# A change to a kernel

A Trainium2 kernel in raw Bass. Each change is traced through the code before it is run; then its result is given, and at the end why.

## The inputs

From the reference program:

~~~python
D_MODEL = 1024
BATCH = 1
SEQ = 512
DEPTH = 1
S5_GROUP = 16
S5_WIDTH = D_MODEL // 2
S5_GROUPS = S5_WIDTH // S5_GROUP
S5_STATE = 64
S5_DT_MIN = 0.001
S5_DT_MAX = 0.1
GLA_HEADS = 4
GLA_VAL_WIDTH = D_MODEL // 2
GLA_DV = GLA_VAL_WIDTH // GLA_HEADS
GLA_DK = GLA_DV // 2
GLA_KEY_WIDTH = GLA_HEADS * GLA_DK
GLA_GATE_RANK = 16
GLA_TAU = 16.0
GLA_CHUNK = 64
D_FF = ((8 * D_MODEL // 3 + 255) // 256) * 256
EPS = 1e-6
IN_SIZES = (S5_WIDTH, GLA_KEY_WIDTH, GLA_KEY_WIDTH, GLA_VAL_WIDTH, GLA_VAL_WIDTH,
            GLA_GATE_RANK, D_MODEL, D_MODEL)
IN_COLS = sum(IN_SIZES)
_first_inputs = first_inputs
_narrow_inputs = first_inputs
LRU_WIDTH = D_MODEL * 5 // 4
LRU_HEADS = 10
LRU_HEAD_DIM = LRU_WIDTH // LRU_HEADS
LRU_C = 8.0
LRU_CONV = 4
POOL_WIDTH = D_MODEL
POOL_WINDOWS = (2, 4, 8, 16)
POOL_GROUPS = len(POOL_WINDOWS)
POOL_GROUP_DIM = POOL_WIDTH // POOL_GROUPS
N_BRANCHES = 2
IN_WIDTH = LRU_WIDTH + POOL_WIDTH + N_BRANCHES * D_MODEL
FFN_CONV = 3
def setup_inputs(seed=0):
    out = dict(first_inputs(seed))
    for name, value in second_inputs(seed + 1).items():
        if name != "x":
            out[name + "_2"] = value
    return out
def setup_inputs(seed=0):
    import zlib
    import numpy as np
    out = dict(_drawn_inputs(seed))
    spreads = {}
    factors = {'s5_glu_b': 3.228,
     'g_mix_2': 8.0,
     'w_in_2': 8.0,
     'b_gate_2': 64.0,
     'conv_a_w_2': 64.0,
     'conv_a_b_2': 64.0,
     'wa_f_2': 64.0,
     'ba_f_2': 64.0,
     'wx_f_2': 64.0,
     'bx_f_2': 64.0,
     'lam_f_2': 64.0,
     'wa_b_2': 64.0,
     'ba_b_2': 64.0,
     'wx_b_2': 64.0,
     'bx_b_2': 64.0,
     'lam_b_2': 64.0,
     'w_pool_2': 8.0,
     'b_pool_2': 64.0,
     'pool_scale_2': 8.0,
     'p_a_2': 64.0,
     'p_b_2': 8.0,
     'w_out_2': 8.0,
     'g_ffn_2': 8.0,
     'w_up_2': 8.0,
     'conv_f_w_2': 8.0,
     'conv_f_b_2': 64.0,
     'w_down_2': 8.0}
    for name, (base, spread) in spreads.items():
        noise = np.random.default_rng([zlib.crc32(name.encode()), seed]).standard_normal(out[name].shape)
        drawn = base * np.exp(spread * noise) if base else spread * noise
        out[name] = __import__('jax').numpy.asarray(drawn.astype(out[name].dtype))
    for name, factor in factors.items():
        out[name] = (out[name] * factor).astype(out[name].dtype)
    return out
~~~

## The kernel

This version passes the check below. Parts that the changes do not touch are left out, as marked.

~~~python
import numpy as np
import concourse.bass as bass
from concourse import mybir
from contextlib import ExitStack
F32 = mybir.dt.float32
F32R = mybir.dt.float32r
U32 = mybir.dt.uint32
ALU = mybir.AluOpType
ACT = mybir.ActivationFunctionType
P = 128
S = 512
D = 1024
KD = D // P
FF = 2816
EPS = 1e-6
HALVES = (12, 10)
assert sum(HALVES) * P == FF
UNIT = 2048
# ... lines 19 to 30 left out
DV, DK, CHUNK = 128, 64, 64
# ... lines 32 to 42 left out
EDGE = max(WINDOWS) // 2
# ... lines 44 to 49 left out
    at = HEAD_FIRST + int(HEAD_EVERY * h)
    return M2["wp"][0] + 1 + at // KD, at % KD
class Tally:
    def __init__(self, sem):
        self.sem, self.base, self.local, self.turn, self.per = sem, 0, 0, None, 0
    def step(self, by=1):
        self.local += by
        return self.value()
# ... lines 58 to 61 left out
def rolled(eng, turns, body, tallies):
    before = [t.base + t.local for t in tallies]
    body(0)
    for t, b in zip(tallies, before):
        t.base, t.local = t.base + t.local, 0
        t.per = t.base - b
    with eng.Fori(1, turns) as it:
        for t in tallies:
            t.turn = it
        body(it)
    for t in tallies:
        assert t.local == t.per
        t.base, t.local, t.turn = t.base + (turns - 1) * t.per, 0, None
def rolled_on(eng, start, end, body, tallies):
    before = [t.base + t.local for t in tallies]
# ... lines 77 to 91 left out
    at, out = 0, {}
    for name, width in names_widths:
# ... lines 94 to 105 left out
def build(nc, A, out):
    ctx = ExitStack()
    with ctx:
        def sem(name):
            return ctx.enter_context(nc.semaphore(name))
# ... lines 111 to 118 left out
        ident = put("ident", [P, P])
        ones = put("ones", [P, P])
        acc = put("acc", [P, S])
        sq = put("sq", [P, S])
        squares = put("squares", [P, 2, S], at=top[0] - 2 * 4 * S)
        diag = put("diag", [P, 4, P])
        ut = put("ut", [P, 2, S])
        nstat = put("nstat", [P, 16])
        inv_late = put("inv_late", [P, S], at=top[0])
# ... lines 128 to 131 left out
        whi = [put(f"whi{i}", [P, UNIT], F32R) for i in range(2)]
        wlo = [put(f"wlo{i}", [P, UNIT], F32R) for i in range(2)]
# ... lines 134 to 141 left out
        hhi = put("hhi", [P, max(HALVES), S], F32R)
        hlo = put("hlo", [P, max(HALVES), S], F32R)
# ... lines 144 to 209 left out
        wg = [diag, put("wg1", [P, 4, P], at=at_kb(42))]
# ... lines 211 to 222 left out
        bank = [ctx.enter_context(nc.psum_tensor(f"bank{i}", [P, S], F32)) for i in range(4)]
        xb_all = ctx.enter_context(nc.psum_tensor("xb", [P, 4, S], F32))
        DB = [bank[0:2], bank[2:4]]
        XB = [xb_all[:, i, :] for i in range(4)]
# ... lines 227 to 238 left out
        w_lo = sem("w_lo")
        pe_done = sem("pe_done")
        evac = [sem("evac0"), sem("evac1")]
# ... lines 242 to 244 left out
        acc_ready = sem("acc_ready")
        sums_out = sem("sums_out")
        rt_ready = sem("rt_ready")
        rs_ready = sem("rs_ready")
        diag_ready = sem("diag_ready")
        spread = sem("spread")
        u_ready = sem("u_ready")
        dve_step = sem("dve_step")
        pool_step = sem("pool_step")
# ... lines 254 to 259 stand in the diff
        sines = sem("sines")
        trig_ready = sem("trig_ready")
        trig_out = sem("trig_out")
        row_in = sem("row_in")
        row_exp = sem("row_exp")
        row_ready = sem("row_ready")
# ... lines 266 to 332 left out
        def pool_banks(nb):
            return XB[0:2], XB[2:4], DB[(nb + M2["wp"][0]) % 2], XB[0:2]
        ffn_widths = sum(([UNIT] * t + [t * P] * KD for t in HALVES), [])
        widths = ffn_widths + [D] + 16 * [UNIT] + 10 * [4 * 2 * P] + 4 * [UNIT] + ffn_widths \
# ... lines 337 to 339 left out
        def _(sp):
            def load(nb, it, src, width):
                if not (isinstance(it, int) and nb + 2 * it < 2):
                    sp.wait_ge(w_lo, nb - 1 + 2 * it)
                sp.dma_start(raw[nb % 2][:, 0:width], src).then_inc(raw_landed[nb % 2], 16)
            def ffn(nb, up, down):
                m0 = 0
                for h, tiles in enumerate(HALVES):
                    def up_turn(it):
                        for j in range(2):
                            load(nb + j, it, up[m0 + j + 2 * it], UNIT)
                    def down_turn(it):
                        for j in range(2):
                            load(nb + j, it, down[h][j + 2 * it], tiles * P)
                    rolled(sp, tiles // 2, up_turn, [])
                    nb += tiles
                    rolled(sp, KD // 2, down_turn, [])
                    nb += KD
                    m0 += tiles
            def trig_to_dram():
                sp.wait_ge(trig_ready, 4)
                for m in range(4):
                    at = 2 * STEP5 * P
                    js = slice(4 * m, 4 * m + 4)
# ... lines 364 to 404 left out
            def mixer1(nb):
# ... lines 406 to 409 left out
                def table(m):
                    sp.dma_start(tab[m][:, :], tab_kept[m]).then_inc(tab_in[m], 16)
                    for i in range(4):
                        rows = slice(F5 * i, F5 * (i + 1))
# ... lines 414 to 454 left out
            def first_loads(src):
                sp.dma_start(vec[:, 0:KD], A["vec"][:, 0:KD]).then_inc(vec_first, 16)
                for q in range(4):
                    cols = slice(q * S, (q + 1) * S)
# ... lines 459 to 465 left out
                sp.dma_start(lam_row[:, :, :], A["lam_rows"]).then_inc(row_in, 16)
            ffn1(A["up1"], (A["down1a"], A["down1b"]))
            mixer1(FFN_UNITS)
            nb = FFN_UNITS + M1_UNITS
            ffn(nb, A["up2"], (A["down2a"], A["down2b"]))
# ... lines 471 to 479 stand in the diff
            steps = Tally(pool_step)
            def then(ins):
# ... lines 482 to 491 stand in the diff
                    pool.memset(kw5[m][:, :, :], 0.0).then_inc(kw_zero, 1)
                for _ in range(1 + PAIRS):
                    inverse_root()
            def mixer2():
                inverse_root(8)
# ... lines 497 to 517 left out
            pool.memset(ones[:, :], 1.0)
            pool.memset(nstat[:, 8:16], -0.5)
            then(pool.memset(ident[:, :], 0.0))
            pool.affine_select(out=ident[:, :], in_=ident[:, :], compare_op=ALU.not_equal, fill=1.0, base=0,
                               pattern=[[-1, P]], channel_multiplier=1).then_inc(const_made, 1)
            pool.wait_ge(const_made, 1)
            inverse_root()
            mixer1()
# ... lines 526 to 532 stand in the diff
                s = nb % 2
                act.wait_ge(raw_landed[s], 16 * (nb // 2 + s) + 16 * it)
                if not (isinstance(it, int) and nb + 2 * it < 2):
                    act.wait_ge(pe_done, nb - 1 + 2 * it)
                act.activation(whi[s][:, 0:width], raw[s][:, 0:width], ACT.Copy).then_inc(w_hi, 1)
            steps = Tally(act_step)
            def then(ins):
                ins.then_inc(act_step, 1)
                act.wait_ge(act_step, steps.step())
# ... lines 542 to 567 left out
            def keep_taps():
                act.wait_ge(taps_done, 1)
                act.activation(taps[:, :, :], XB[2], ACT.Copy).then_inc(taps_kept_in, 1)
            def mixer1(nb):
                widths = [D] + 16 * [UNIT] + 10 * [4 * 2 * P] + 4 * [UNIT]
                def bank_of(i, m):
                    return DB[(nb + i) % 2][m][:, :]
                def log_gate():
                    for m in range(2):
                        act.wait_ge(z_neg, m + 1)
                        b = VECS["gla_a_up_b"] + m
                        last = act.activation(lt[:, m, :], XB[m][:, :], ACT.Abs, bias=vec[:, b:b + 1])
                    then(last)
                    then(act.activation(lt[:, :, :], lt[:, :, :], ACT.Exp, scale=-1.0))
                    act.activation(lt[:, :, :], lt[:, :, :], ACT.Ln, bias=ones[:, 0:1]).then_inc(ln_out, 1)
# ... lines 583 to 590 left out
                def keep_kend():
                    act.wait_ge(kend_out, 1)
                    for half in range(2):
                        act.activation(kend_t[:, 2 * half:2 * half + 2, :, :], XB[half][:, :], ACT.Copy)\
                            .then_inc(kend_in, 1)
                def keep_o(p):
# ... lines 597 to 599 left out
                    act.activation(ut[:, 0, :], XB[3][:, :], ACT.Copy)
                    act.activation(ut[:, 1, :], XB[3][:, :], ACT.Square).then_inc(o_kept, 1)
# ... lines 602 to 609 left out
                def gelu_z(m):
                    act.wait_ge(y5_out, m + 1)
                    act.activation(z_f[:, m, :].rearrange("p (c s) -> p s c", s=STEP5),
                                   XB[2].rearrange("p (s c) -> p s c", s=STEP5), ACT.Gelu_apprx_tanh)\
# ... lines 614 to 645 left out
            def mixer2(nb):
# ... lines 647 to 654 left out
                def lru_functions(h):
# ... lines 656 to 661 left out
                    for d in range(2):
                        for n, (name, dst) in enumerate((("ba", ut[:, d, :]), ("bx", lru_i[:, q, d, :]))):
                            c = VECS[name + "_" + "fb"[d] + "_2"] + h
                            last = act.activation(dst, XB[2 * d + n][:, :], ACT.Sigmoid, bias=vec[:, c:c + 1])
# ... lines 666 to 692 left out
            def gate_tile(nb, func):
                s = nb % 2
                act.wait_ge(gate_in, n_gates.step())
                act.activation(sil[:, s, :], cva[:, s, :], func).then_inc(act_tile, 1)
            def ffn(nb, func):
                for h, tiles in enumerate(HALVES):
                    def up_turn(it):
                        alone = isinstance(it, int)
                        for j in range(2):
                            high(nb + j, it, UNIT)
                            if not (alone and it == 0):
                                gate_tile(nb + j, func)
                    def down_turn(it):
                        for j in range(2):
                            high(nb + j, it, tiles * P)
                            if isinstance(it, int) and it == 0:
                                gate_tile(nb - 2 + j, func)
                    up_turn(0)
                    rolled_on(act, 1, tiles // 2, up_turn, [n_gates])
                    nb += tiles
                    rolled(act, KD // 2, down_turn, [])
                    nb += KD
# ... lines 715 to 732 left out
            def first_high():
# ... lines 734 to 737 left out
                for k in range(KD):
# ... lines 739 to 741 left out
                    if k % 2 == 0:
                        q = k // 2
                        cols = slice(q * S, (q + 1) * S)
                        act.wait_ge(piece_in[q], 16)
                        act.activation(whi[0][:, cols], raw[0][:, cols], ACT.Copy)\
# ... lines 747 to 755 left out
            ffn(nb, ACT.Silu)
            mixer2(nb + FFN_UNITS)
            nb += FFN_UNITS + M2_UNITS
            ffn(nb, ACT.Gelu_apprx_tanh)
        @block.tensor
        def _(pe):
            def product(dst, w, cols, hi, lo, first, last):
                wh, wl = w[0][:, cols], w[1][:, cols]
                pe.matmul(dst, wh, hi, start=first, stop=False)
                pe.matmul(dst, wh, lo, start=False, stop=False)
                return pe.matmul(dst, wl, hi, start=False, stop=last)
            def unit(nb, it, K, M, hi, lo, ready=None, between={}, pieces=False):
                s = nb % 2
                if not pieces:
                    pe.wait_ge(w_lo, nb + 1 + 2 * it)
                if not (isinstance(it, int) and nb + 2 * it < 2):
                    pe.wait_ge(evac[s], nb // 2 + it)
                for k in range(K):
# ... lines 774 to 777 left out
                    if pieces and k % 2 == 0:
                        pe.wait_ge(*((piece_lo, k // 2 + 1) if k < KD - 2 else (w_lo, 1)))
                    for m in range(M):
                        at = (k * M + m) * P
                        last = product(DB[s][m][:, :], (whi[s], wlo[s]), slice(at, at + P),
                                       hi[:, k, :], lo[:, k, :], k == 0, k == K - 1)
                last.then_inc(pe_done, 1)
            nacc = Tally(acc_ready)
            ndiag = Tally(diag_ready)
            def sum_squares(accs=(acc,)):
                pe.wait_ge(acc_ready, nacc.step())
                for n, a in enumerate(accs):
                    for c in range(4):
                        last = pe.matmul(XB[0][:, 4 * n + c:4 * n + c + 1], a[:, c * P:(c + 1) * P],
                                         ones[:, 0:1], start=True, stop=True)
                last.then_inc(sums_out, 1)
            def spread_roots(to=1):
                pe.wait_ge(diag_ready, ndiag.step())
                for c in range(4):
                    last = pe.matmul(XB[to][:, c * P:(c + 1) * P], ones[:, :], diag[:, c, :],
                                     start=True, stop=True)
                last.then_inc(spread, 1)
            rooted = {7: [sum_squares]}, {3: [spread_roots]}
            rooted_first = {}, {2: [sum_squares], 5: [spread_roots]}
# ... lines 802 to 805 left out
            def build_taps():
                pe.wait_ge(read_ready, STEP5 + 1)
                for j in range(T5):
                    m, rows = j // 4, slice(F5 * (j % 4), F5 * (j % 4 + 1))
                    for part in range(2):
# ... lines 811 to 817 stand in the diff
                        for j in range(2):
                            unit(nb + j, it, KD, 2, uhi, ulo,
                                 u_tile if alone and j == 0 and h == 0 else None,
                                 rooted[j] if alone and h == 0 else {}, alone and nb + j == 0)
                    def down_turn(it):
                        alone = isinstance(it, int)
                        for j in range(2):
                            unit(nb + j, it, tiles, 1, hhi, hlo,
                                 (lambda k: pe.wait_ge(h_ready, hs[0] + k + 1)) if alone and j == 0 else None,
# ... lines 827 to 833 stand in the diff
            def mixer1(nb):
                def a_up():
                    pe.wait_ge(aup_in, 16)
                    pe.wait_ge(evac[nb % 2], nb // 2 + 1)
                    for m in range(2):
                        last = pe.matmul(XB[m][:, :], aup[:, m * P:(m + 1) * P], alow[:, :], start=True, stop=True)
                    last.then_inc(aup_out, 1)
                def v_unit(i, side):
                    s = (nb + i) % 2
                    pe.wait_ge(w_lo, nb + i + 1)
                    pe.wait_ge(evac[s], (nb + i) // 2)
                    for t in range(PAIRS):
                        dst = DB[s][t // 2][:, (t % 2) * 2 * P:(t % 2 + 1) * 2 * P]
                        tok = slice(t * P, (t + 1) * P)
                        for k in range(KD):
# ... lines 849 to 851 left out
                            cols = slice(k * 2 * P, (k + 1) * 2 * P)
                            pe.matmul(dst, uhi[:, k, tok], whi[s][:, cols], start=k == 0, stop=False)
                            pe.matmul(dst, uhi[:, k, tok], wlo[s][:, cols], start=False, stop=False)
                            last = pe.matmul(dst, ulo[:, k, tok], whi[s][:, cols], start=False, stop=k == KD - 1)
                    last.then_inc(pe_done, 1)
                def turn_kend():
                    pe.wait_ge(gla_in, 1)
                    for p in range(PAIRS):
                        for g in range(2):
                            at = ((p % 2) * 2 + g) * P
                            last = pe.transpose(XB[p // 2][:, at:at + P], k_f[:, g, p * P:(p + 1) * P], ident[:, :])
                    last.then_inc(kend_out, 1)
                def head(h):
                    return h // 2, slice(DK * (h % 2), DK * (h % 2) + DK)
                def q_of(h):
                    return eq if h % 2 else q_f
                def scores(p):
# ... lines 869 to 873 left out
                    tok = slice(p * P, (p + 1) * P)
                    for h in range(4):
                        g, rows = head(h)
                        last = pe.matmul(XB[2][:, h * P:(h + 1) * P], ek[:, g, tok], q_of(h)[:, g, tok],
                                         start=True, stop=True)
                    last.then_inc(scores_out, 1)
                def state_steps(p):
# ... lines 881 to 883 left out
                    for c in range(2):
                        rows_t = slice(c * CHUNK, (c + 1) * CHUNK)
                        for h in range(4):
                            g, rows = head(h)
                            last = pe.matmul(XB[c][rows, g * P:(g + 1) * P],
# ... lines 889 to 891 left out
                def outputs(p):
# ... lines 893 to 896 left out
                    for h in range(4):
                        g, rows = head(h)
                        pe.matmul(XB[3][:, h * P:(h + 1) * P], v_t[:, p, h * DV:(h + 1) * DV],
                                  s_t[:, p % 2, h, :], start=True, stop=False)
                        for c in range(2):
                            at = h * P + c * CHUNK
                            tok = slice(p * P + c * CHUNK, p * P + (c + 1) * CHUNK)
                            last = pe.matmul(XB[3][:, at:at + CHUNK], st[:, g, 2 * p + c, :],
                                             q_of(h)[:, g, tok], start=False, stop=c == 1)
                    last.then_inc(o_out, 1)
                def o_sums(p):
                    pe.wait_ge(o_kept, p + 1)
                    for h in range(4):
                        last = pe.matmul(XB[0][:, h:h + 1], ut[:, 1, h * P:(h + 1) * P], ones[:, 0:1],
                                         start=True, stop=True)
                    last.then_inc(sums_out, 1)
                def o_spread(p):
                    pe.wait_ge(diag_ready, ndiag.step())
                    for h in range(4):
                        last = pe.matmul(XB[1][:, h * P:(h + 1) * P], ones[:, :], diag[:, h, :], start=True, stop=True)
                    last.then_inc(spread, 1)
                def drive(m):
                    pe.wait_ge(tab_in[m], 80)
                    s = (nb + M1["s5"] + m // 2) % 2
                    pe.wait_ge(evac[s], (nb + M1["s5"] + m // 2) // 2 + 1)
# ... lines 922 to 927 left out
                    for part in range(2):
                        for s in range(STEP5):
                            at = (2 * s + part) * P
                            for i in range(4):
                                rows = slice(F5 * i, F5 * (i + 1))
                                last = pe.matmul(XB[i][:, part * C5:(part + 1) * C5], tab[m][rows, at:at + P],
                                                 s5in[m][rows, s, :], start=s == 0, stop=s == STEP5 - 1)
                    last.then_inc(bu_out, 1)
                def read_out(m):
                    pe.wait_ge(kw_ready, m + 1)
                    pe.wait_ge(bu_read, m + 1)
                    for d in range(STEP5):
                        pe.matmul(XB[2][:, d * C5:S], kw5[m][:, d, :], s5in[m][:, 0:STEP5 - d, :],
                                  start=d == 0, stop=False)
                    pe.wait_ge(state_ready, m + 1)
                    for k in range(STEP5):
                        for part in range(2):
                            for i in range(4):
                                rows = slice(F5 * i, F5 * (i + 1))
                                at = 2 * STEP5 * P + 2 * S + (2 * k + part) * P + F5 * i
                                last = pe.matmul(XB[2][rows, k * C5:(k + 1) * C5], tab[m][:, at:at + F5],
# ... lines 949 to 953 left out
                between[1] = {0: [sum_squares], 4: [spread_roots]}
# ... lines 955 to 978 left out
            def mixer2(nb):
                def head_gates(h):
# ... lines 981 to 987 left out
                    for n in range(4):
                        last = pe.matmul(XB[n][:, :], wg[q][:, n, :], xa[:, h, :],
                                         start=True, stop=True)
                    last.then_inc(lru_out, 1)
                def pool_unit(i):
                    s = (nb + i) % 2
                    pe.wait_ge(w_lo, nb + i + 1)
                    pe.wait_ge(evac[s], (nb + i) // 2)
                    for g in range(4):
                        if g == 3:
                            pe.wait_ge(wp_read, 1)
                        for k in range(2):
                            pe.wait_ge(pooled, 2 * g + k + 1)
                            for m in range(2):
                                at = ((2 * g + k) * 2 + m) * P
                                last = product(pool_banks(nb)[g][m][:, :], (whi[s], wlo[s]), slice(at, at + P),
# ... lines 1004 to 1006 left out
                between[0] = {5: [lambda: sum_squares((acc, acc_2))]}
                between[1] = {1: [spread_roots], 5: [lambda: spread_roots(2)]}
# ... lines 1009 to 1022 left out
                    else:
                        unit(nb + i, 0, KD, 2, mix_hi_2, mix_lo_2, lambda k: pe.wait_ge(mixed, KD + k + 1))
                us[0] += KD
            ffn(0, rooted_first, {0: [build_taps]})
            mixer1(FFN_UNITS)
            nb = FFN_UNITS + M1_UNITS
# ... lines 1029 to 1037 stand in the diff
            def then(ins):
                ins.then_inc(dve_step, 1)
                dve.wait_ge(dve_step, steps.step())
            def col(name, k=0):
                c = VECS[name] + k
                return vec[:, c:c + 1]
            def square_in(k):
                then(dve.tensor_tensor(out=sq[:, :], in0=x[:, k, :], in1=x[:, k, :], op=ALU.mult))
                then(dve.tensor_tensor(out=acc[:, :], in0=acc[:, :], in1=sq[:, :], op=ALU.add))
            def low(n, it=0, width=None):
                s = n % 2
                width = width or widths[n]
                dve.wait_ge(w_hi, n + 1 + 2 * it)
                dve.tensor_tensor(out=wlo[s][:, 0:width], in0=raw[s][:, 0:width],
                                  in1=whi[s][:, 0:width].bitcast(F32), op=ALU.subtract).then_inc(w_lo, 1)
            n_norm = Tally(sums_out)
            n_rs = Tally(rs_ready)
            n_spread = Tally(spread)
            def means(sums, over):
                dve.wait_ge(sums_out, n_norm.step())
                dve.tensor_scalar(nstat[:, 0:4], sums, 1.0 / over, EPS, ALU.mult, ALU.add).then_inc(rt_ready, 1)
                dve.wait_ge(rs_ready, n_rs.step())
            def root():
                dve.engine_nop().then_inc(acc_ready, 1)
                means(XB[0][:, 0:4], D)
                diagonals(0)
                dve.wait_ge(spread, n_spread.step())
            def diagonals(at):
                for c in range(4):
                    last = dve.tensor_scalar(diag[:, c, :], ident[:, :], nstat[:, at + c:at + c + 1], None, ALU.mult)
                last.then_inc(diag_ready, 1)
# ... lines 1069 to 1075 left out
            def keep_inverse(inv):
                then(dve.tensor_copy(inv[:, :], XB[1][:, :]))
            def norm_x(gain, ready, bank):
                for k in range(KD):
                    dve.scalar_tensor_tensor(out=x[:, k, :], in0=x[:, k, :], scalar=col(gain, k),
                                             in1=bank[:, :], op0=ALU.mult, op1=ALU.mult).then_inc(ready, 1)
            gates = Tally(act_tile)
            n_h = Tally(h_ready)
            def split_h(src, m):
                then(dve.tensor_copy(hhi[:, m, :], src))
                dve.tensor_tensor(out=hlo[:, m, :], in0=src, in1=hhi[:, m, :].bitcast(F32),
                                  op=ALU.subtract).then_inc(h_ready, 1)
            def up_tile(nb, it, m, inv, width):
                s = nb % 2
                dve.wait_ge(pe_done, nb + 1 + 2 * it)
                dve.tensor_tensor(out=cva[:, s, :], in0=DB[s][0][:, :], in1=inv[:, :], op=ALU.mult)\
                   .then_inc(gate_in, 1)
                dve.tensor_tensor(out=cvb[:, s, :], in0=DB[s][1][:, :], in1=inv[:, :], op=ALU.mult)\
                   .then_inc(evac[s], 1)
                dve.wait_ge(evac[s], nb // 2 + 1 + it)
                low(nb + 2, it, width)
                dve.wait_ge(act_tile, gates.step())
                then(dve.tensor_tensor(out=ht[:, s, :], in0=cvb[:, s, :], in1=sil[:, s, :], op=ALU.mult))
            def turn(g):
                js = slice(4 * g, 4 * g + 4)
# ... lines 1101 to 1109 left out
            def trig(g):
                dve.wait_ge(sines, g + 1)
                js = slice(4 * g, 4 * g + 4)
# ... lines 1113 to 1118 left out
            def row_steps():
                tt, ts, stt = dve.tensor_tensor, dve.tensor_scalar, dve.scalar_tensor_tensor
# ... lines 1121 to 1124 left out
                then(ts(n, th, 1.0 / TAU, ROUND, ALU.mult, ALU.add))
                then(ts(n, n, ROUND, None, ALU.subtract))
                for part in (TAU_1, TAU_2):
                    then(stt(out=th, in0=n, scalar=-part, in1=th, op0=ALU.mult, op1=ALU.add))
                stt(out=th, in0=n, scalar=-TAU_3, in1=th, op0=ALU.mult, op1=ALU.add).then_inc(row_ready, 1)
            def row_factors():
                tt, ts, stt = dve.tensor_tensor, dve.tensor_scalar, dve.scalar_tensor_tensor
                dve.wait_ge(row_sines, 1)
                then(tt(out=ut[:, 0, :], in0=row_c[:, :], in1=row_c[:, :], op=ALU.mult))
                stt(out=ut[:, 1, :], in0=row_c[:, :], scalar=2.0, in1=row_d[:, :], op0=ALU.mult, op1=ALU.mult)
                then(ts(ut[:, 0, :], ut[:, 0, :], -2.0, 1.0, ALU.mult, ALU.add))
# ... lines 1136 to 1173 left out
            def conv_tile(nb, it, m, inv, width):
                s = nb % 2
                dve.wait_ge(pe_done, nb + 1 + 2 * it)
                dve.tensor_tensor(out=conv_src[:, 0, :], in0=DB[s][0][:, :], in1=inv[:, :], op=ALU.mult)
                dve.tensor_tensor(out=conv_src[:, 1, :], in0=DB[s][1][:, :], in1=inv[:, :], op=ALU.mult)\
                   .then_inc(evac[s], 1)
                dve.wait_ge(evac[s], nb // 2 + 1 + it)
                low(nb + 2, it, width)
                for half, dst in ((0, cva), (1, cvb)):
# ... lines 1183 to 1188 left out
                    ins = dve.scalar_tensor_tensor(out=dst[:, s, 0:S - 1], in0=src[:, 1:S], scalar=tap[2],
                                                   in1=dst[:, s, 0:S - 1], op0=ALU.mult, op1=ALU.add)
                    if half:
                        then(ins)
                    else:
# ... lines 1194 to 1200 stand in the diff
                            tile(nb + j, it, 2 * it + j + sum(HALVES[:h]), inv, width)
                            split_h(ht[:, (nb + j) % 2, :], 2 * it + j)
                    def down_turn(it, after=(tiles * P, tiles * P)):
                        for j in range(2):
                            s, m = (nb + j) % 2, 2 * it + j
                            dve.wait_ge(pe_done, nb + j + 1 + 2 * it)
                            dve.scalar_tensor_tensor(out=x[:, m, :], in0=DB[s][0][:, :], scalar=share,
                                                     in1=x[:, m, :], op0=ALU.mult, op1=ALU.add).then_inc(evac[s], 1)
                            dve.wait_ge(evac[s], (nb + j) // 2 + 1 + it)
                            if h == 1 and then_gain:
                                prepare(then_gain, m)
                            if after[j]:
                                low(nb + j + 2, it, after[j])
                            if h == 1:
                                square_in(m)
                                if twice:
                                    then(dve.scalar_tensor_tensor(out=sq[:, :], in0=x[:, m, :],
                                                                  scalar=gains[:, 0, bass.ds(m, 1)],
                                                                  in1=x[:, m, :], op0=ALU.mult, op1=ALU.mult))
                                    then(dve.tensor_tensor(out=acc_2[:, :], in0=acc_2[:, :], in1=sq[:, :],
                                                           op=ALU.add))
                    rolled(dve, tiles // 2 - 1, up_turn, [gates, steps])
                    up_turn(tiles // 2 - 1, tiles * P)
                    nb += tiles
                    if h == 1:
                        if twice:
                            dve.memset(acc_2[:, :], 0.0)
                        then(dve.memset(acc[:, :], 0.0))
                    rolled(dve, KD // 2 - 1, down_turn, [steps])
# ... lines 1230 to 1237 stand in the diff
                    jobs[0, 2 + 2 * g] = lambda g=g: turn(g)
                    jobs[0, 3 + 2 * g] = lambda g=g: trig(g)
                jobs[0, 18] = row_factors
                jobs[0, 19] = lambda: (drive_power(2), drive_power(1))
                jobs[1, 1] = lambda: drive_power(0)
# ... lines 1243 to 1245 left out
                for h, tiles in enumerate(HALVES):
# ... lines 1247 to 1252 left out
                    if h == 1:
                        then(dve.memset(acc[:, :], 0.0))
                    for m in range(KD):
                        s = (nb + m) % 2
                        dve.wait_ge(pe_done, nb + m + 1)
                        dve.scalar_tensor_tensor(out=x[:, m, :], in0=DB[s][0][:, :], scalar=0.5, in1=x[:, m, :],
                                                 op0=ALU.mult, op1=ALU.add).then_inc(evac[s], 1)
                        dve.wait_ge(evac[s], (nb + m) // 2 + 1)
# ... lines 1261 to 1269 left out
            def small5():
                tt, ts, stt = dve.tensor_tensor, dve.tensor_scalar, dve.scalar_tensor_tensor
# ... lines 1272 to 1276 left out
                then(ts(v(2), v(3), 1.0 / TAU, ROUND, ALU.mult, ALU.add))
                then(ts(v(2), v(2), ROUND, None, ALU.subtract))
                for part in (TAU_1, TAU_2, TAU_3):
                    then(stt(out=v(3), in0=v(2), scalar=-part, in1=v(3), op0=ALU.mult, op1=ALU.add))
# ... lines 1281 to 1283 left out
                then(ts(v(7), v(7), -2.0, 1.0, ALU.mult, ALU.add))
                then(stt(out=v(8), in0=v(5), scalar=2.0, in1=v(6), op0=ALU.mult, op1=ALU.mult))
# ... lines 1286 to 1290 left out
                then(ts(v(7), v(7), 1.0, None, ALU.subtract))
# ... lines 1292 to 1304 left out
                then(ts(v(9), v(8), -1.0, None, ALU.mult))
                then(ts(v(11), v(3), 1.0 / TAU, None, ALU.mult))
                then(ts(v(12), v(11), ROUND13, ROUND13, ALU.add, ALU.subtract))
                then(tt(out=v(13), in0=v(11), in1=v(12), op=ALU.subtract))
            def small_lru():
                tt, ts, stt = dve.tensor_tensor, dve.tensor_scalar, dve.scalar_tensor_tensor
# ... lines 1311 to 1314 left out
                then(ts(v(3), v(2), 2.0, None, ALU.add))
# ... lines 1316 to 1318 left out
                then(ts(v(4), v(3), 1.0 / 15, 1.0 / 13, ALU.mult, ALU.add))
                for n in (11, 9, 7, 5, 3, 1):
                    then(tt(out=v(4), in0=v(4), in1=v(3), op=ALU.mult))
                    then(ts(v(4), v(4), 1.0 / n, None, ALU.add))
                then(stt(out=v(4), in0=v(4), scalar=2.0, in1=v(2), op0=ALU.mult, op1=ALU.mult))
                then(ts(v(3), lams, -1.0, 0.0, ALU.mult, ALU.max))
                then(tt(out=v(4), in0=v(4), in1=v(3), op=ALU.add))
                ts(v(0), v(4), LRU_C, None, ALU.mult)
                then(ts(v(1), v(4), -LRU_C, None, ALU.mult))
            def mixer2(nb):
                tt, ts, stt = dve.tensor_tensor, dve.tensor_scalar, dve.scalar_tensor_tensor
                def bank_of(i, m):
                    return DB[(nb + i) % 2][m][:, :]
                def done(i):
                    dve.wait_ge(pe_done, nb + i + 1)
                def freed(i, ins):
                    s = (nb + i) % 2
                    ins.then_inc(evac[s], 1)
                    dve.wait_ge(evac[s], (nb + i) // 2 + 1)
# ... lines 1338 to 1341 left out
                def conv_in(u):
                    i = M2["ua"][u]
                    done(i)
                    for m in range(2):
                        ins = tt(out=ut[:, m, :], in0=bank_of(i, m), in1=inv_late[:, :], op=ALU.mult)
                    freed(i, ins)
                    for m in range(2):
                        n = 2 * u + m
                        src, dst = ut[:, m, :], xa[:, n, :]
                        tap = [col("conv_a_w_2", HEADS * k + n) for k in range(4)]
                        then(ts(dst, src, tap[2], col("conv_a_b_2", n), ALU.mult, ALU.add))
                        for k, off in ((0, 2), (1, 1)):
                            then(stt(out=dst[:, off:S], in0=src[:, 0:S - off], scalar=tap[k], in1=dst[:, off:S],
                                     op0=ALU.mult, op1=ALU.add))
                        stt(out=dst[:, 0:S - 1], in0=src[:, 1:S], scalar=tap[3], in1=dst[:, 0:S - 1],
                            op0=ALU.mult, op1=ALU.add).then_inc(xa_ready, 1)
                    dve.wait_ge(xa_ready, 2 * (u + 1))
                def windows(g):
                    i = M2["ub"][g]
                    done(i)
                    for m, src in enumerate((win[0], win_odd)):
                        ins = tt(out=src[:, EDGE:EDGE + S], in0=bank_of(i, m), in1=inv_late[:, :], op=ALU.mult)
                    freed(i, ins)
                    for m, src in enumerate((win[0], win_odd)):
# ... lines 1366 to 1374 left out
                        sums, tok = now[:, EDGE:EDGE + S], src[:, EDGE:EDGE + S]
# ... lines 1376 to 1457 left out
                def two_roots():
                    dve.engine_nop().then_inc(acc_ready, 1)
                    dve.wait_ge(sums_out, n_norm.step())
# ... lines 1461 to 1464 left out
                    ts(nstat[:, 4:8], nstat[:, 4:8], EPS, None, ALU.add).then_inc(rt_ready, 1)
                    dve.wait_ge(rs_ready, n_rs.step())
                    then(tt(out=nstat[:, 4:8], in0=nstat[:, 0:4], in1=nstat[:, 4:8], op=ALU.mult))
                    diagonals(4)
                    dve.wait_ge(spread, n_spread.step())
# ... lines 1470 to 1473 left out
                dve.wait_ge(spread, n_spread.step())
# ... lines 1475 to 1507 left out
            def mixer1(nb):
                tt, ts, stt = dve.tensor_tensor, dve.tensor_scalar, dve.scalar_tensor_tensor
# ... lines 1510 to 1513 left out
                def freed(i, ins):
                    s = (nb + i) % 2
                    ins.then_inc(evac[s], 1)
                    dve.wait_ge(evac[s], (nb + i) // 2 + 1)
# ... lines 1518 to 1587 left out
                def pair_out(p):
                    dve.wait_ge(spread, n_spread.step())
                    tok = slice(p * P, (p + 1) * P)
# ... lines 1591 to 1641 left out
                def glu(u):
                    i = M1["glu"] + u
                    for m in range(2):
                        n = 2 * u + m
                        dve.wait_ge(glu_act, n + 1)
                        tt(out=sq[:, :], in0=z_f[:, n, :], in1=ut[:, m, :], op=ALU.mult).then_inc(glu_used, 1)
# ... lines 1648 to 1652 left out
                    dve.engine_nop().then_inc(evac[(nb + i) % 2], 1)
                    low(nb + i + 2)
                def merge(i, m, a, b):
                    done(i)
                    for n in range(2):
                        ins = tt(out=sq[:, :], in0=bank_of(i, n), in1=a[:, m + n, :], op=ALU.mult)
# ... lines 1659 to 1662 left out
                        then(tt(out=sq[:, :], in0=sq[:, :], in1=b[:, m + n, :], op=ALU.add))
                        then(dve.tensor_copy(mix_hi_1[:, m + n, :], sq[:, :]))
                        tt(out=mix_lo_1[:, m + n, :], in0=sq[:, :], in1=mix_hi_1[:, m + n, :].bitcast(F32),
# ... lines 1666 to 1675 left out
                root()
# ... lines 1677 to 1685 left out
                for m in range(2):
                    ts(la[:, m, :], XB[m], col("gla_a_up_b", m), 0.0, ALU.add, ALU.min).then_inc(z_neg, 1)
# ... lines 1688 to 1745 left out
                then(dve.memset(acc[:, :], 0.0))
# ... lines 1747 to 1749 left out
            then(dve.memset(acc[:, :], 0.0))
            dve.wait_ge(vec_first, 16)
            for k in range(KD):
# ... lines 1753 to 1757 left out
                if k % 2 == 0:
                    q = k // 2
                    cols = slice(q * S, (q + 1) * S)
                    dve.wait_ge(*((piece_hi, q + 1) if q < 3 else (w_hi, 1)))
                    dve.tensor_tensor(out=wlo[0][:, cols], in0=raw[0][:, cols], in1=whi[0][:, cols].bitcast(F32),
                                      op=ALU.subtract).then_inc(piece_lo if q < 3 else w_lo, 1)
            low(1)
            for k in range(KD):
                dve.wait_ge(first_sq, k + 1)
                then(dve.tensor_tensor(out=acc[:, :], in0=acc[:, :], in1=first_squares[:, k, :], op=ALU.add))
            dve.wait_ge(vec_in, 16)
            dve.wait_ge(const_made, 1)
            root()
# ... lines 1771 to 1775 left out
            root()
            keep_inverse(inv_late)
            tt = dve.tensor_tensor
            final, g2 = (vec[:, VECS[n]:VECS[n] + KD] for n in ("final_norm", "g_mix_2"))
            tt(out=gains[:, 0, :], in0=final, in1=final, op=ALU.mult)
            then(tt(out=gains[:, 1, :], in0=final, in1=g2, op=ALU.mult))
            ffn(nb, up_tile, inv_late, then_gain=lambda m: gains[:, 1, bass.ds(m, 1)], twice=True)
            mixer2(nb + FFN_UNITS)
# ... lines 1784 to 1792 stand in the diff
                                ).reshape(n // (m * P), P, -1)
def up_units(a, b):
    w = np.stack([a, b]).reshape(2, KD, P, FF // P, P)
    return np.ascontiguousarray(w.transpose(3, 2, 1, 0, 4)).reshape(FF // P, P, UNIT)
def state_tiles_of(w):
# ... lines 1798 to 1807 left out
def lay_out(inp):
# ... lines 1809 to 1814 left out
    for name in ("ffn1_norm", "mix_norm", "ffn2_norm", "final_norm", "g_mix_2", "g_ffn_2", "g_final_2",
# ... lines 1816 to 1832 left out
    at = np.cumsum([0, 512, 256, 256, 512, 512, 16, D, D])
# ... lines 1834 to 1858 left out
def kernel(**inputs):
# ... lines 1860 to 1865 left out
    out = nc.dram_tensor("out_xT", (D, S), F32, kind="ExternalOutput").ap()
# ... lines 1867 to 1869 left out
~~~

## The check

Each version is built for the chip and then run in the instruction-level simulator with its race detector on. The run must end, and the outputs must be finite and agree with the reference within bounds. A version can fail by a data race, a semaphore race, a deadlock, NaN or inf, wrong values, a read of memory that it has not written, or a refusal by the build. The simulator fills memory that was never written with NaN and refuses most reads of bytes that still belong to an earlier tile.

## Change 1, to the kernel above

~~~diff
--- before.py
+++ after.py
@@ -254,6 +254,7 @@
         act_step = sem("act_step")
         stored = sem("stored")
         out_ready = sem("out_ready")
+        tail_out = sem("tail_out")
         s5_exp = sem("s5_exp")
         s5_angle = sem("s5_angle")
         turned = sem("turned")
@@ -471,9 +472,12 @@
             mixer2(nb + FFN_UNITS)
             nb += FFN_UNITS + M2_UNITS
             ffn(nb, A["up3"], (A["down3a"], A["down3b"]))
-            for k in range(KD):
-                sp.wait_ge(out_ready, k + 1)
-                sp.dma_start(out[k * P:(k + 1) * P, :], x[:, k, :]).then_inc(stored, 16)
+            for t in range(2):
+                tok = slice(t * S // 2, (t + 1) * S // 2)
+                for k in range(0, KD, 2):
+                    sp.wait_ge(out_ready, KD * t + k + 2)
+                    sp.dma_start(out[k * P:(k + 2) * P, tok].rearrange("(m p) s -> p m s", p=P), x[:, k:k + 2, tok])\
+                        .then_inc(stored, 16)
             sp.wait_ge(stored, 16 * KD)
         @block.gpsimd
         def _(pool):
@@ -482,10 +486,10 @@
                 ins.then_inc(pool_step, 1)
                 pool.wait_ge(pool_step, steps.step())
             norms = Tally(rt_ready)
-            def inverse_root(width=4):
+            def inverse_root(width=4, at=0):
                 pool.wait_ge(rt_ready, norms.step())
-                pool.tensor_tensor(out=nstat[:, 0:width], in0=nstat[:, 0:width], in1=nstat[:, 8:8 + width],
-                                   op=ALU.pow).then_inc(rs_ready, 1)
+                pool.tensor_tensor(out=nstat[:, at:at + width], in0=nstat[:, at:at + width],
+                                   in1=nstat[:, 8:8 + width], op=ALU.pow).then_inc(rs_ready, 1)
             def mixer1():
                 pool.wait_ge(x_done, KD)
                 for m in range(4):
@@ -526,7 +530,8 @@
             inverse_root()
             mixer2()
             inverse_root()
-            inverse_root()
+            inverse_root(2, 0)
+            inverse_root(2, 2)
         @block.scalar
         def _(act):
             def high(nb, it, width):
@@ -811,7 +816,36 @@
                         last = pe.matmul(XB[2][rows, m * P:(m + 1) * P], b_in[:, part, j, :],
                                          read_all[:, 0:STEP5, part, j, :], start=part == 0, stop=part == 1)
                 last.then_inc(taps_done, 1)
-            def ffn(nb, rooted=rooted, between_down={}):
+            def last_pair(nb, tiles):
+                pe.wait_ge(w_lo, nb + 2)
+                for j in range(2):
+                    pe.wait_ge(evac[(nb + j) % 2], (nb + j) // 2)
+                for t in range(2):
+                    tok = slice(t * S // 2, (t + 1) * S // 2)
+                    for j in range(2):
+                        s = (nb + j) % 2
+                        for k in range(tiles):
+                            if t and j == 0 and k == 4:
+                                half_sums(0)
+                            if t and j and k == 1:
+                                half_spread(0)
+                            last = product(DB[s][t][:, 0:S // 2], (whi[s], wlo[s]), slice(k * P, (k + 1) * P),
+                                           hhi[:, k, tok], hlo[:, k, tok], k == 0, k == tiles - 1)
+                        last.then_inc(tail_out, 1)
+                half_sums(1)
+                half_spread(1)
+            def half_sums(t):
+                pe.wait_ge(acc_ready, nacc.step())
+                for c in range(2 * t, 2 * t + 2):
+                    last = pe.matmul(XB[2 * t][:, c:c + 1], acc[:, c * P:(c + 1) * P], ones[:, 0:1],
+                                     start=True, stop=True)
+                last.then_inc(sums_out, 1)
+            def half_spread(t):
+                pe.wait_ge(diag_ready, ndiag.step())
+                for c in range(2 * t, 2 * t + 2):
+                    last = pe.matmul(XB[2 * t + 1][:, c * P:(c + 1) * P], ones[:, :], diag[:, c, :], start=True, stop=True)
+                last.then_inc(spread, 1)
+            def ffn(nb, rooted=rooted, between_down={}, ends=False):
                 for h, tiles in enumerate(HALVES):
                     def up_turn(it):
                         alone = isinstance(it, int)
@@ -827,7 +861,11 @@
                                  between_down if alone and j == 1 and h == 1 else {})
                     rolled(pe, tiles // 2, up_turn, [])
                     nb += tiles
-                    rolled(pe, KD // 2, down_turn, [])
+                    if ends and h == 1:
+                        rolled(pe, KD // 2 - 1, down_turn, [])
+                        last_pair(nb + KD - 2, tiles)
+                    else:
+                        rolled(pe, KD // 2, down_turn, [])
                     nb += KD
                     hs[0] += tiles
                 us[0] += KD
@@ -1029,9 +1067,7 @@
             ffn(nb)
             mixer2(nb + FFN_UNITS)
             nb += FFN_UNITS + M2_UNITS
-            ffn(nb)
-            sum_squares()
-            spread_roots()
+            ffn(nb, ends=True)
         @block.vector
         def _(dve):
             steps = Tally(dve_step)
@@ -1194,7 +1230,7 @@
                         ins.then_inc(gate_in, 1)
                 dve.wait_ge(act_tile, gates.step())
                 then(dve.tensor_tensor(out=ht[:, s, :], in0=cvb[:, s, :], in1=sil[:, s, :], op=ALU.mult))
-            def ffn(nb, tile, inv, share=0.5, then_gain=None, twice=False):
+            def ffn(nb, tile, inv, share=0.5, then_gain=None, twice=False, ends=False):
                 for h, tiles in enumerate(HALVES):
                     def up_turn(it, width=UNIT):
                         for j in range(2):
@@ -1230,8 +1266,47 @@
                     nb += KD
                     following = (widths + [0, 0])[nb:nb + 2]
                     nb -= KD
-                    down_turn(KD // 2 - 1, following)
+                    if ends and h == 1:
+                        last_pair(nb + KD - 2)
+                    else:
+                        down_turn(KD // 2 - 1, following)
                     nb += KD
+            def last_pair(nb):
+                tt, ts, stt = dve.tensor_tensor, dve.tensor_scalar, dve.scalar_tensor_tensor
+                def add_in(t, j):
+                    m, tok = KD - 2 + j, slice(t * S // 2, (t + 1) * S // 2)
+                    dve.wait_ge(tail_out, 2 * t + j + 1)
+                    then(tt(out=x[:, m, tok], in0=DB[(nb + j) % 2][t][:, 0:S // 2], in1=x[:, m, tok], op=ALU.add))
+                    then(tt(out=sq[:, tok], in0=x[:, m, tok], in1=x[:, m, tok], op=ALU.mult))
+                    last = tt(out=acc[:, tok], in0=acc[:, tok], in1=sq[:, tok], op=ALU.add)
+                    if j:
+                        last.then_inc(acc_ready, 1)
+                    else:
+                        then(last)
+                def half_root(t):
+                    dve.wait_ge(sums_out, n_norm.step())
+                    ts(nstat[:, 2 * t:2 * t + 2], XB[2 * t][:, 2 * t:2 * t + 2], 1.0 / D, EPS, ALU.mult, ALU.add)\
+                        .then_inc(rt_ready, 1)
+                    dve.wait_ge(rs_ready, n_rs.step())
+                    for c in range(2 * t, 2 * t + 2):
+                        last = ts(diag[:, c, :], ident[:, :], nstat[:, c:c + 1], None, ALU.mult)
+                    last.then_inc(diag_ready, 1)
+                def scaled(t, ms):
+                    tok = slice(t * S // 2, (t + 1) * S // 2)
+                    for m in ms:
+                        stt(out=x[:, m, tok], in0=x[:, m, tok], scalar=col("g_final_2", m), in1=XB[2 * t + 1][:, tok],
+                            op0=ALU.mult, op1=ALU.mult).then_inc(out_ready, 1)
+                add_in(0, 0)
+                add_in(0, 1)
+                half_root(0)
+                add_in(1, 0)
+                dve.wait_ge(spread, n_spread.step())
+                scaled(0, range(5))
+                add_in(1, 1)
+                scaled(0, range(5, KD))
+                half_root(1)
+                dve.wait_ge(spread, n_spread.step())
+                scaled(1, range(KD))
             def ffn1():
                 jobs = {(0, 1): small5, (0, 13): row_steps, (1, 2): small_lru}
                 for g in range(4):
@@ -1784,9 +1859,7 @@
             nb += FFN_UNITS + M2_UNITS
             root()
             keep_inverse(inv_late)
-            ffn(nb, conv_tile, inv_late, share=1.0)
-            root()
-            norm_x("g_final_2", out_ready, XB[1])
+            ffn(nb, conv_tile, inv_late, share=1.0, ends=True)
 def tiles(w, m):
     k, n = w.shape
     return np.ascontiguousarray(w.reshape(k // P, P, n // (m * P), m * P).transpose(2, 1, 0, 3)
~~~

### Trace

**Step 1. The hunks, in order.**
- Semaphores: `tail_out` is added.
- SP: the eight row stores become two token halves of four stores each, two tiles of `x` per store, waiting on `out_ready` and adding to `stored`.
- Pool: `inverse_root` gains `at`. The final call becomes two calls of width 2 on `nstat[:, 0:2]` and `[:, 2:4]`.
- PE: `last_pair`, `half_sums` and `half_spread` are new. They use DB[s][0], DB[s][1], XB[0..3], `acc`, `diag`, `hhi`, `hlo`, `whi` and `wlo`. `ffn` gains `ends`, which cuts the last down loop to three turns. The closing `sum_squares` and `spread_roots` go.
- DVE: `ffn` gains `ends`. A new `last_pair` works on `x`, `sq`, `acc`, `nstat`, `diag` and `out_ready`. The closing `root` and `norm_x` go.

**Step 2. Stores.** For t=0, k takes 0, 2, 4, 6 and the waits are 2, 4, 6, 8. For t=1 they are 10, 12, 14, 16. DVE increments `out_ready` in the order m=0..4 of half 0, m=5..7 of half 0, then m=0..7 of half 1, giving 5, 8, 16. So value 8·t+k+2 means tiles k and k+1 of half t are scaled. Eight stores of 16 make 128, and `sp.wait_ge(stored, 16 * KD)` asks for 128. Only the full total is waited for, so sharing one semaphore among stores in flight is harmless. The destination `"(m p) s -> p m s"` is [128, 2, 256], as is `x[:, k:k + 2, tok]`; partitions are dim 0 on the SBUF side. While half 0 is read by DMA, DVE writes only columns 256..511 or tiles whose stores have not been released.

**Step 3. What PE waits for before the last pair.** Call its first unit n. `unit` would have waited for `w_lo` n+1 and then n+2; the new code waits for n+2 at once. Does DVE reach n+2 without the pair? The DVE loop `rolled(dve, KD // 2 - 1, down_turn, [steps])` keeps its default `after`, so turn it=2 runs `low` for n and n+1. Those need `w_hi`, and ACT's `high` for n+1 needs `pe_done` n, meaning units through n-1. PE's three turns supply that. Both `evac` thresholds, n//2 and (n+1)//2, are the counts of earlier units in each slot, reached in turn it=2. No circle forms. The removed `pe_done` increments for n and n+1 have no waiter: the last DVE turn that waited on them is replaced, and no weight unit follows. The removed `evac` increments likewise have none.

**Step 4. `hhi` and `hlo`.** The `h_ready` waits sit in the first trip (`alone and j == 0`), covering all ten k. That trip still runs as `body(0)`, so the last pair reads finished data.

**Step 5. Product banks.** t=0 writes DB[s][0][:, 0:256] and t=1 writes DB[s][1][:, 0:256]. DB[s][1] was last used by up units, read before an `evac` increment. Within the pair, the four groups fall in four separate banks, so could the calls inside a group disturb one? `half_sums(0)` enters the t=1, j=0 group at k=4 and `half_spread(0)` enters j=1 at k=1, but they write XB[0] and XB[1]. The Trainium skill's PSUM page limits the clearing by a first matmul to its own bank, so the open partial sums stay.

**Step 6. The handshake by hand.** PE finishes (t0,j0), `tail_out` 1; then (t0,j1), 2. DVE `add_in(0,0)` and `add_in(0,1)` wait for 1 and 2; the second raises `acc_ready`. PE, at k=4 of (t1,j0), waits for that, sums columns c=0,1 and raises `sums_out`. DVE `half_root(0)` writes `nstat[:, 0:2]` and raises `rt_ready`; Pool raises `rs_ready`; DVE writes diag 0 and 1 and raises `diag_ready`. PE meanwhile finishes (t1,j0), `tail_out` 3, and waits for the diag at k=1 of j=1. DVE `add_in(1,0)` needs 3, available without the spread. PE spreads; DVE takes `spread`, scales five tiles, then needs `tail_out` 4, which PE reaches alone. `add_in(1,1)` raises `acc_ready`; PE `half_sums(1)`; the second root; `half_spread(1)`; the last scaling. Each of `nacc`, `ndiag`, `n_norm`, `n_rs`, `n_spread` and Pool's `norms` steps twice, against two increments each. No deadlock appears. Each semaphore has one incrementing engine here, so no wait can be met by another's count.

**Step 7. PSUM conflicts.** While PE fills (t0,j1), DVE reads DB[s0][0]; during t=1 DVE reads the bank-0 tiles while PE writes bank-1 tiles. `scaled(0, range(5, KD))` reads XB[1] while PE may run `half_sums(1)` into XB[2]. That is why `XB[2 * t]` matters: different banks. XB[3] is read only after the second `spread`.

XB[2] and XB[3] were last used in mixer2. Could an old ACT read still run? ACT's later `high` instructions, in a FIFO queue, precede `w_hi`, which leads to `w_lo` and PE. DVE's old reads precede `evac`. Some of those mixer lines are left out, but this chain covers reads by either engine. DVE reads only columns PE wrote: XB[0][:, 0:2], XB[2][:, 2:4], XB[1][:, 0:256], XB[3][:, 256:512].

**Step 8. DVE read-after-write.** A semaphore is needed even on one engine. In `add_in`, x and sq are each followed by `then`; for j=0 the acc write too. For j=1 the acc write only raises `acc_ready`; does a DVE instruction read those columns afterwards? Half 0's are not touched again, since `add_in(1, ...)` takes columns 256..511, and half 1's second write is the last. `sq[:, tok]` is rewritten in `add_in(0,1)` after `then(last)`. `nstat` is read for diag after `rs_ready`. PE's first sums read acc columns 0..255 and DVE's later adds update 256..511; PE's first spread reads diag 0,1 and DVE later writes 2,3: disjoint.

**Step 9. Values and legality.** `share=1.0` matches a plain add. The first three turns square tiles 0..5 into the zeroed `acc`; the pair adds 6 and 7. Half t uses tokens 256t on, c=2t and 2t+1. Pool's exponents come from `nstat[:, 8:10]`, set to -0.5, also for `at=2`. Every new DVE instruction has at most one PSUM tensor input; Pool touches only SBUF. Earlier diag use as `wg[0]` ends in mixer2, before another root already rewrote it. One more semaphore is small against the 256 on the core, of which some are reserved, though the full list is not printed.

**Step 10. Weighing.** No fault was found. The riskiest new access is DVE reading XB[1] in `scaled(0, range(5, KD))` while PE starts the second sums; it is closed by `XB[2 * t]`, which sends them to another bank. Next is the early store of half 0, closed by the `KD * t + k + 2` wait. The forecast is a pass, with residual doubt over lines left out.

Verdict before the run: it passes the check (chance of passing: 90 in 100).

### Result

The version passed the check. It also gave the right result on a Trainium2 chip.

## Why change 1 passed

A near version failed with a data race:

~~~text
PsumBankConflict: PSUM bank conflict (core 0): PE WRITE(bank2) and the earlier DVE READ(bank2) both use PSUM bank 2, partitions 0-31, and nothing orders them: the earlier instruction is DVE instruction #1667 and engine PE is only synchronized with DVE instructions through #1664.
Prior Instruction I-11630 : DVE TensorTensor wait:S[tail_out]>=1 out=[dt.float32@x_72_set+3072:[[4096, 128], [1, 256]]] in=[dt.float32@bank2_set:[[512, 128], [1, 256]], dt.float32@x_72_set+3072:[[4096, 128], [1, 256]]] op=AluOpType.add  update:S[dve_step]++1
[cut]
~~~

From that version to this one (the hunks that bear on the fault; 4 others are left out):

~~~diff
--- before.py
+++ after.py
@@ -830,5 +830,5 @@
                             if t and j and k == 1:
                                 half_spread(0)
-                            last = product(DB[s][0][:, tok], (whi[s], wlo[s]), slice(k * P, (k + 1) * P),
+                            last = product(DB[s][t][:, 0:S // 2], (whi[s], wlo[s]), slice(k * P, (k + 1) * P),
                                            hhi[:, k, tok], hlo[:, k, tok], k == 0, k == tiles - 1)
                         last.then_inc(tail_out, 1)
@@ -1277,5 +1277,5 @@
                     m, tok = KD - 2 + j, slice(t * S // 2, (t + 1) * S // 2)
                     dve.wait_ge(tail_out, 2 * t + j + 1)
-                    then(tt(out=x[:, m, tok], in0=DB[(nb + j) % 2][0][:, tok], in1=x[:, m, tok], op=ALU.add))
+                    then(tt(out=x[:, m, tok], in0=DB[(nb + j) % 2][t][:, 0:S // 2], in1=x[:, m, tok], op=ALU.add))
                     then(tt(out=sq[:, tok], in0=x[:, m, tok], in1=x[:, m, tok], op=ALU.mult))
                     last = tt(out=acc[:, tok], in0=acc[:, tok], in1=sq[:, tok], op=ALU.add)
~~~

The change splits the last two down tiles into token halves, so DVE adds one half while PE computes the next. The place most easily broken is the PSUM bank that both touch. Here `product(DB[s][t][:, 0:S // 2], ...)` puts the second half in another bank, and `add_in` reads `DB[(nb + j) % 2][t][:, 0:S // 2]`.

The near version wrote and read `DB[s][0][:, tok]`: both halves of a tile lay in one bank, in different columns. The message names the DVE add that waits `S[tail_out]>=1`. Its output starts at `x` offset 3072, which is 6·512, so it is `add_in(0, 0)`, reading columns 0 to 255 of `bank2`, that is `DB[1][0]`. The PE write is not printed in full; it is likely the t=1, j=0 group, whose first products come before `half_sums(0)` waits on `acc_ready`, so nothing holds PE back. With `t` choosing the bank, those products go to `DB[1][1]`, which no DVE instruction is then reading.

The deciding rule, that two engines on one bank and 32-partition quadrant collide even at disjoint columns, comes from the message and from the Trainium skill's PSUM page, which reports a hardware error for it.

The trace in hindsight. The forecast was right. Step 7's first sentence decides it: during t=1 "DVE reads the bank-0 tiles while PE writes bank-1 tiles"; step 5 gives the four banks.

Step 7 is false in "That is why `XB[2 * t]` matters": `half_sums` at `XB[0]` would also miss `XB[1]`, which `scaled(0, range(5, KD))` reads.

Step 10 is false in "it is closed by `XB[2 * t]`", for the same reason; the riskiest access is the PE write at t=1 beside the DVE read at t=0, closed by `DB[s][t]`.

Step 7's account of older reads of `XB[2]` and `XB[3]` rests partly on left-out lines; the pass and the chip run settle that doubt for these inputs.

To carry over. When a matmul output is split into column halves so that one engine reads a half while PE computes the next, check that the halves lie in different PSUM banks, since disjoint columns of one bank still collide.
